# A change to a kernel

A Trainium2 kernel in raw Bass. Each change is traced through the code before it is run; then its result is given, and at the end why.

## The inputs

From the reference program:

~~~python
D_MODEL = 1024
BATCH = 1
SEQ = 512
DEPTH = 2
GRID_W = 64
CTX_LEN = 256
EPS = 1e-6
N_Q_HEADS = 8
N_KV_HEADS = 2
HEAD_DIM = 64
ATTN_WIDTH = N_Q_HEADS * HEAD_DIM
KV_WIDTH = N_KV_HEADS * HEAD_DIM
QKV_WIDTH = ATTN_WIDTH + 2 * KV_WIDTH
Q_BLOCK = 128
ROPE_THETA = 10000.0
CHUNK = 128
GMLP_GROUPS = 4
GMLP_WIDTH = D_MODEL // 4
CONV_WIDTH = D_MODEL // 4
CONV_K = 31
MIX_WIDTH = ATTN_WIDTH + GMLP_WIDTH + CONV_WIDTH
IN_WIDTH = QKV_WIDTH + 2 * GMLP_WIDTH + 2 * CONV_WIDTH
PEER_HEADS = 8
N_KEYS = 128
N_EXPERTS = N_KEYS * N_KEYS
PEER_TOPK = 16
PEER_QDIM = 256
PEER_TOKEN_BLOCK = 128
ALPHA = (2 * DEPTH) ** 0.25
BETA = (8 * DEPTH) ** -0.25
kernel_name = "hybrid_parallel_heads_peer_dit_block"
~~~

The reference program's inputs, by name, type and shape:

~~~text
x: float32 [1, 512, 1024]
c: float32 [1, 1024]
ctx: float32 [1, 256, 1024]
c_ctx: float32 [1024]
w_mod: float32 [2, 1024, 6144]
b_mod: float32 [2, 6144]
w_in: float32 [2, 1024, 1792]
q_norm_g: float32 [2, 64]
k_norm_g: float32 [2, 64]
gmlp_ln_g: float32 [2, 256]
gmlp_ln_b: float32 [2, 256]
gmlp_w_s: float32 [2, 4, 128, 128]
gmlp_b_s: float32 [2, 4, 128]
conv_w_dw: float32 [2, 31, 256]
conv_b_dw: float32 [2, 256]
conv_ln_g: float32 [2, 256]
conv_ln_b: float32 [2, 256]
conv_w_pw: float32 [2, 256, 256]
conv_b_pw: float32 [2, 256]
w_out: float32 [2, 1024, 1024]
ln1_g: float32 [2, 1024]
ln1_b: float32 [2, 1024]
ln2_g: float32 [2, 1024]
ln2_b: float32 [2, 1024]
peer_w_q: float32 [2, 1024, 2048]
peer_sub_keys: float32 [2, 8, 2, 128, 128]
peer_u: float32 [2, 16384, 1024]
peer_v: float32 [2, 16384, 1024]
~~~

## The kernel

This version passes the check below. Parts that the changes do not touch are left out, as marked.

~~~python
from contextlib import ExitStack
import concourse.bass as bass
from concourse import mybir
ALU = mybir.AluOpType
ACT = mybir.ActivationFunctionType
AX_X = mybir.AxisListType.X
F32 = mybir.dt.float32
U32 = mybir.dt.uint32
P = 128
D = 1024
KD = D // P
DEPTH = 2
LAT, CTXL = 512, 256
NLAT, NCTX = LAT // P, CTXL // P
NB = NLAT + NCTX
TOK = LAT + CTXL
EPS = 1e-6
HD = 64
# ... lines 19 to 26 left out
TAPS = 31
PAD = TAPS // 2
PH = 8
NK = 128
TOPK = 16
NEXP = NK * NK
SLOTS = PH * TOPK
# ... lines 34 to 36 left out
BW = 256
OUTC = D // BW
QC = 2 * PH * P // BW
MODS = 6
MG = 4
UR, VR = 6, 8
# ... lines 43 to 50 left out
BLOCKS = [NB, NLAT]
# ... lines 52 to 74 left out
def block_at(layer, place):
    return (place + NLAT) % NB if BLOCKS[layer] == NB else place
# ... lines 77 to 89 left out
class Stage:
    def __init__(self, kind, layer, members, pace, front, base):
        self.kind, self.layer, self.members, self.pace, self.front, self.base = kind, layer, members, pace, front, base
# ... lines 93 to 101 left out
        if kind in "IR":
# ... lines 103 to 109 left out
            g |= {"i_mm": m * n, "i_ev": m * n, "i_qr": q, "i_qn": q, "i_tu": len(self.items), "i_ta": len(self.act_items)}
            if self.full:
                g |= {k: n for k in ("i_vs", "i_vr", "i_vn", "i_yg", "i_gl")}
        if kind == "T":
            g = {"t_end": 1}
            self.slots = 16 if n == NLAT else 12
        if kind == "C":
            g = {k: n for k in ("c_ct", "c_cy", "c_st", "c_rt", "c_cn", "c_si", "c_tr", "c_se")} | {"c_pw": 2, "c_pe": 2}
        if kind == "K":
            g = {"sk_ld": 16, "sk_tr": 4, "sk_ev": 4}
        if kind == "D":
            g = {k: NQ * n for k in ("at_s", "at_max", "at_exp", "at_rcp", "at_nrm", "at_t", "at_tev", "at_pv", "at_oev")}
        if kind == "F":
# ... lines 123 to 129 stand in the diff
    def chunks(self):
        if self.kind == "M":
            return self.c1 - self.c0
        if self.kind in "IR":
            return len(self.kinds)
        return {"F": OUTC, "G": QC}.get(self.kind, 0)
    def plan(self):
        n = self.n
        at = {k: c * n for c, k in enumerate(self.kinds)}
# ... lines 139 to 152 left out
def program():
    base, every, chunks = {}, [], 0
    def one(spec, front):
# ... lines 156 to 159 left out
        for name, count in s.gives.items():
            base[name] = base.get(name, 0) + count
        every.append(s)
        return s
    def part(specs, front):
        return [tuple(one(x, front) for x in spec) if isinstance(spec[0], tuple) else one(spec, front) for spec in specs]
    front, beside = [], []
    for layer in range(DEPTH):
        front.append(part(FRONT[layer], True))
        beside.append(part(BESIDE[layer], False))
    return every, front, beside, base
# ... lines 171 to 177 stand in the diff
        self.earlier = [{n: sum(totals(k)[n] for k in range(layer)) for n in totals(0)} for layer in range(DEPTH)]
    def __getitem__(self, name):
        return self.sems[name]
    def at(self, layer, name, count):
        return self.sems[name], self.earlier[layer][name] + count
    def of(self, stage, name, count):
        return self.sems[name], stage.base.get(name, 0) + count
def build(nc, a, rope_cos, rope_sin, out, debug=None):
    with ExitStack() as ctx:
        def sb(name, shape, dt=F32):
            return ctx.enter_context(nc.sbuf_tensor(name, shape, dt))
        def sem(name):
            return ctx.enter_context(nc.semaphore(name))
        every, front, beside, _ = program()
# ... lines 192 to 203 left out
        ident = sb("ident", [P, P])
# ... lines 205 to 224 left out
        cin = sb("cin", [P, 2, LAT + 2 * PAD])
        QS_AT = 2 * KD * BW
        ROWS_AT = QS_AT + 2 * 3 * P
        LROWS_AT = ROWS_AT + 5 * D
        V_RING = LROWS_AT + 4 * D
        U_RING = V_RING + VR * D
        ARENA = U_RING + UR * D
        arena = sb("arena", [P, ARENA])
        PS = ctx.enter_context(nc.psum_tensor("PS", [P, 8, 512], F32))
        PSf = PS[:, :, :].rearrange("p b n -> p (b n)")
        modd = nc.dram_tensor("modd", (DEPTH, 2, 6 * D), F32).ap()
# ... lines 236 to 260 left out
        w2, qs, frows, lrows, vring, uring = carve(arena, 0, ARENA, [2, KD, BW], [2, 3 * P], [5, D], [4, D], [VR, D], [UR, D])
# ... lines 262 to 274 left out
        modst = hTl[:, :, :].rearrange("p k n -> p (k n)")[:, 0:MODS * BW].rearrange("p (g n) -> p g n", g=MODS)
        bias1, = carve(arena, ROWS_AT, LROWS_AT, [MODS, BW])
        def streams(q):
            return slice(WIN * q, WIN * q + 2)
# ... lines 279 to 297 left out
        def frow(s, i):
            if s.context or s.front:
                return lrows[:, i, :] if i < 4 else (row4 if s.context else row4_1)
            return frows[:, i, :]
# ... lines 302 to 333 left out
        S = Signals({n: sem(n) for n in names})
# ... lines 335 to 339 left out
        for s in every:
            for c in range(s.chunks()):
# ... lines 342 to 349 left out
                loads = 16
                if s.kind in "IR" and s.kinds[c][0] == "q":
                    loads = 64
                value = uses.get((kind, slot), 0) + loads
                uses[(kind, slot)] = value
                place_of[(s.chunk, c)] = (kind, nth, slot, value)
        def chunk_at(s, c):
            kind, _, slot, _ = place_of[(s.chunk, c)]
            return {"pre": wpre, "up": upre}[kind][slot] if kind != "w2" else w2[:, slot, :, :]
        def landed(kind, slot):
            return {"pre": s_wp, "up": s_up, "w2": s_w2}[kind][slot]
        def idle(s):
            for _ in range(s.members[0]):
# ... lines 363 to 368 stand in the diff
            return PS[:, 2:6, 0:KD], PS[:, 6, 0:GROUPS + 2 * (TAPS + 2)], PS[:, 7, :]
        def staged(parts, table, clock):
            for part in parts:
                group = [table[s.kind](s) for s in (part if isinstance(part, tuple) else (part,)) if s.kind != "W"]
                if not isinstance(part, tuple) and part.kind == "W":
                    while clock[0] < part.members[0]:
# ... lines 375 to 388 left out
        def earlier(eng, s, *names):
            for name in names:
                if s.base.get(name, 0):
                    eng.wait_ge(S[name], s.base[name])
        block = ctx.enter_context(nc.Block())
        @block.sync
        def _(sp):
# ... lines 396 to 404 left out
            def chunk(s, c):
# ... lines 406 to 408 left out
                if (kind, slot) in holder:
                    sp.wait_ge(*used(*holder[(kind, slot)]))
                holder[(kind, slot)] = (s, c)
                if s.kind == "M":
# ... lines 413 to 415 left out
                    sp.dma_start(flat_dst, w[:, 2 * part:2 * part + 2, :]).then_inc(ready, 16)
                    return
                if s.kind in "IR":
                    w = a["w_in"][s.layer]
                    k = s.kinds[c]
                    if k[0] == "q":
                        for j in range(2):
                            for g in range(NKV):
                                h = g * REP + 2 * int(k[1]) + j
                                part = slice((j * NKV + g) * HD, (j * NKV + g + 1) * HD)
                                sp.dma_start(dst[:, :, part], w[:, h * HD:(h + 1) * HD].rearrange("(k p) n -> p k n", p=P)).then_inc(ready, 16)
                        return
                    at = {"kv": AW, "u": QKV, "gv": QKV + GW, "a": QKV + 2 * GW, "g": QKV + 2 * GW + CW}[k]
                    sp.dma_start(dst, w[:, at:at + BW].rearrange("(k p) n -> p k n", p=P)).then_inc(ready, 16)
                    return
                src = (a["w_out"] if s.kind == "F" else a["peer_w_q"])[s.layer]
                sp.dma_start(dst, src[:, c * BW:(c + 1) * BW].rearrange("(k p) n -> p k n", p=P)).then_inc(ready, 16)
            def row(dst, src, done):
                sp.dma_start(dst, src.partition_broadcast(P)).then_inc(done, 16)
            def small_weights(s):
                l = s.layer
                ws, rows, bsr = raw0 if s.front else raw1
                for dst, src in ((rows[0:TAPS, :], a["conv_w_dw"][l]), (rows[TAPS:TAPS + 1, :], a["conv_b_dw"][l:l + 1, :]),
                                 (rows[TAPS + 1:TAPS + 2, :], a["conv_b_pw"][l:l + 1, :]), (bsr[0:GROUPS, :], a["gmlp_b_s"][l]),
                                 (ws, a["gmlp_w_s"][l].rearrange("g p q -> p g q")), (wpw, a["conv_w_pw"][l].rearrange("(k p) n -> p k n", p=P))):
                    sp.dma_start(dst, src).then_inc(S["lw_ld"], 16)
# ... lines 442 to 444 left out
            def bias_rows(s):
                if s.layer:
                    earlier(sp, s, "ph_h", "q_s")
                b = a["b_mod"][s.layer].rearrange("(g q n) -> q g n", g=MODS, q=4)
                for q in range(4):
                    sp.dma_start((bias1 if s.layer else bias0)[streams(q), :, :], b[q].partition_broadcast(2)).then_inc(S["b_ld"], 16)
            def store_mod(s):
                sp.wait_ge(*S.of(s, "m_ev", s.gives["m_ev"]))
                lo, hi = s.stored[0], s.stored[-1] + 1
                to = modd[s.layer].rearrange("s (g q n) -> q s g n", g=MODS, q=4)
                for q in range(4):
                    sp.dma_start(to[q][:, lo:hi, :], modst[streams(q), lo:hi, :]).then_inc(S["m_st"], 16)
                sp.wait_ge(*S.of(s, "m_st", s.gives["m_st"]))
            def mixer_rows(s):
# ... lines 459 to 464 stand in the diff
                    mod = {0: 2, 3: 4, 4: 3}.get(i)
                    src = a[("ln1_g", "ln1_b")[i - 1]][s.layer] if mod is None else modd[s.layer, stream, mod * D:(mod + 1) * D]
                    row(frow(s, i), src, S["f_rows"])
            def last_rows(layer):
                streams = 2 if BLOCKS[layer] == NB else 1
                for stream in range(streams):
                    row(lrows[:, stream, :], modd[layer, stream, 5 * D:6 * D], S["l_rows"])
                row(lrows[:, 2, :], a["ln2_g"][layer], S["l_rows"])
                row(lrows[:, 3, :], a["ln2_b"][layer], S["l_rows"])
            def sub_keys(s):
                sp.dma_start(sk, a["peer_sub_keys"][s.layer].rearrange("h s k d -> k (h s) d")).then_inc(S["sk_ld"], 16)
            def flat(parts):
                return [s for part in parts for s in (part if isinstance(part, tuple) else (part,))]
            k0, m0, l0, i0, d0, m1, t0, c0, m2, f0 = flat(front[0])
            g0 = beside[0][0]
            for c in range(WP):
                chunk(m0, c)
            bias_rows(m0)
# ... lines 483 to 486 left out
            chunk(i0, 0)
            small_weights(l0)
            for c in range(1, i0.chunks()):
# ... lines 490 to 503 left out
            for layer in range(DEPTH):
                todo = (flat(front[layer]) if layer else []) + flat(beside[layer][0 if layer else 1:])
                if layer:
                    sp.wait_ge(*S.at(layer - 1, "g_idx", PH * BLOCKS[layer - 1]))
                    sub_keys([s for s in todo if s.kind == "K"][0])
                for s in todo:
                    if s.kind == "L":
                        earlier(sp, s, "ph_h", "i_he", "i_qn")
                        small_weights(s)
                    if s.kind == "M":
                        bias_rows(s)
                    if s.kind == "F" and s.front:
                        sp.wait_ge(*S.at(layer - 1, "g_ud", SLOTS * BLOCKS[layer - 1]))
# ... lines 517 to 529 stand in the diff
                    if s.kind == "M":
                        store_mod(s)
            for t in range(NLAT):
                sp.wait_ge(*S.at(DEPTH - 1, "ep", t + 1))
                sp.dma_start(out[0, t * P:(t + 1) * P, :], X[:, t, :]).then_inc(s_out, 16)
            sp.wait_ge(s_out, 16 * NLAT)
        @block.gpsimd
        def _(pool):
# ... lines 538 to 540 left out
            ch(pool.iota(ident[:, :], [[1, P]], base=0, channel_multiplier=-1, allow_small_or_imprecise_dtypes=True))
            pool.iota(iota16[:, :], [[1, TOPK]], base=0, channel_multiplier=0, allow_small_or_imprecise_dtypes=True).then_inc(s_const, 1)
            pool.tensor_scalar(ident[:, :], ident[:, :], 0.0, None, ALU.is_equal).then_inc(s_const, 1)
            pool.memset(spread[:, :], 0.0).then_inc(s_const, 1)
            pool.memset(cin[:, :, :], 0.0).then_inc(s_cin, 1)
            pool.wait_ge(s_wp[0], 16)
            pool.dma_start(X[:, NLAT:NB, :], a["ctx"][0].rearrange("(b p) d -> p b d", p=P)).then_inc(s_loadc, 16)
            pool.wait_ge(S["lw_ev"], 1)
            pool.dma_start(X[:, 0:NLAT, :], a["x"][0].rearrange("(b p) d -> p b d", p=P)).then_inc(s_load0, 16)
            pool.dma_start(cosT[:, :, :, :].rearrange("p b a f -> p b (a f)"), rope_cos.rearrange("(b p) f -> p b f", p=P)).then_inc(s_load0, 16)
            pool.dma_start(sinT[:, :, :, :].rearrange("p b a f -> p b (a f)"), rope_sin.rearrange("(b p) f -> p b f", p=P)).then_inc(s_load0, 16)
            for layer in range(DEPTH):
# ... lines 553 to 565 left out
                def v_rows(g):
                    pair, half = divmod(g, 2)
                    pool.wait_ge(*S.at(layer, "g_ti", pair + 1))
                    for k in range(TOPK):
                        n = g * TOPK + k
                        if n >= VR:
                            pool.wait_ge(*S.at(layer, "g_vd", n - VR + 1))
# ... lines 573 to 592 left out
        def _(act):
            own = Chain(act, c_act)
            def copy(dst, src):
                return act.activation(dst, src, ACT.Copy)
            def root_of(dst, src, done, scale=1.0):
                return act.activation(dst, src, ACT.Sqrt, bias=eps[:, 0:1], scale=scale).then_inc(S[done], 1)
# ... lines 599 to 602 left out
            copy(order4[:, :].rearrange("p (q i) -> p q i", q=4), ident[:, :].rearrange("p (i q) -> p q i", q=4)).then_inc(s_order, 1)
            act.wait_ge(s_cin, 1)
            def small(s):
# ... lines 606 to 609 left out
                copy(modc[:, :, :, :, :].rearrange("p q a k s -> p q (a k s)"), columns).then_inc(S["lw_ev"], 1)
# ... lines 611 to 613 left out
                copy(cols[:, :], taps_at).then_inc(S["lw_ev"], 1)
                act.wait_ge(*S.of(s, "lw_tr", 3))
                copy(wsT, spatial.rearrange("p (g n) -> p g n", g=GROUPS)).then_inc(S["lw_ev"], 1)
                yield
            def projected(s):
                n, ta = s.n, [0]
                earlier(act, s, "t_end", "c_pe", "ph_h", "at_pv", "q_s", "i_tu", "m_st")
                def piece(f):
                    k, j = s.kinds[f // n], f % n
                    t, bank, dst = s.members[j], PS[:, 2 + f % 4, 0:BW], pj(s, s.kinds[f // n], j)
                    act.wait_ge(*S.of(s, "i_mm", f + 1))
                    if f == 0 and s.fresh:
                        act.wait_ge(*S.of(s, "i_tr", n))
                    if k == "kv" or k[0] == "q":
# ... lines 628 to 636 left out
                        ins.then_inc(S["i_ev"], 1)
                        act.wait_ge(*S.of(s, "i_ev", f + 1))
                        root_of(sq[:, j, at:at + heads], sq[:, j, at:at + heads], "i_qr", 1.0 / HD)
                    else:
                        how = {"a": ACT.Copy, "g": ACT.Sigmoid}.get(k, ACT.Gelu_apprx_tanh)
                        act.activation(dst, bank, how).then_inc(S["i_ev"], 1)
                def turned(r):
                    _, _, k, j = s.items[r]
                    t, bank = s.members[j], PS[:, 6 + r % 2, :]
                    act.wait_ge(*S.of(s, "i_tu", r + 1))
# ... lines 647 to 654 left out
                    ins.then_inc(S["i_ta"], 1)
                gv0 = s.first.get("gv")
                for i in range(s.begin, s.slots):
# ... lines 658 to 667 left out
                    if 0 <= i - 2 < n:
                        j, stream = i - 2, int(s.members[i - 2] >= NLAT)
# ... lines 670 to 675 left out
                        ins.then_inc(S["i_he"], 1)
# ... lines 677 to 689 left out
            def convolved(s):
                n = s.n
                _, cy, sT = conv(s)
                for i in range(n + 4):
                    if i < n:
                        act.wait_ge(*S.of(s, "c_ct", i + 1))
                        copy(cy[:, i, :], PS[:, 2 + i % 2, 0:CW]).then_inc(S["c_cy"], 1)
# ... lines 697 to 702 left out
                    if 0 <= i - 3 < n:
                        j = i - 3
                        act.wait_ge(*S.of(s, "c_tr", j + 1))
                        copy(sT[:, :, j * P:(j + 1) * P], PS[:, 4 + j % 2, 0:CW].rearrange("p (k n) -> p k n", k=2)).then_inc(S["c_se"], 1)
                    if i == n + 3:
                        for mo in range(2):
                            at = GROUPS + mo * (TAPS + 2) + TAPS + 1
                            act.wait_ge(*S.of(s, "c_pw", mo + 1))
                            dst = hTl[:, 6 + mo, s.members[0] * P:(s.members[0] + n) * P] if s.members[0] < NLAT else hTc[:, 6 + mo, :]
                            act.activation(dst, PS[:, 6 + mo, 0:n * P], ACT.Identity, bias=cols[:, at:at + 1]).then_inc(S["c_pe"], 1)
                    yield
            def keyed(s):
                for _ in range(6 if s.layer == 0 else 0):
                    yield
                for j in range(4):
                    act.wait_ge(*S.of(s, "sk_tr", j + 1))
                    copy(skT[:, 4 * j:4 * j + 4, :], PS[:, key_bank(s, j), :].rearrange("p (k n) -> p k n", k=4)).then_inc(S["sk_ev"], 1)
                yield
            def attention(s):
# ... lines 722 to 727 left out
                def exponential(u):
# ... lines 729 to 732 left out
                    act.activation(probs[:, u % 3, 0:nk], PSf[:, (2 + 2 * (u % 2)) * 512:(2 + 2 * (u % 2)) * 512 + nk], ACT.Exp,
                                   bias=tiny[:, col:col + 1], scale=SCALE, accum_out=tiny[:, 4 + col:5 + col]).then_inc(S["at_exp"], 1)
# ... lines 735 to 738 left out
                def turned(u):
                    act.wait_ge(*S.of(s, "at_t", u + 1))
                    if u >= 2:
                        act.wait_ge(*S.of(s, "at_pv", u - 1))
                    nk = keys(u)
                    copy(probsT[:, u % 2, 0:nk], PSf[:, 6 * 512:6 * 512 + nk]).then_inc(S["at_tev"], 1)
                def result(u):
                    t, h = units[u]
                    act.wait_ge(*S.of(s, "at_pv", u + 1))
                    half = slice((h % 2) * HD, (h % 2 + 1) * HD)
                    dst = hTl[half, h // 2, t * P:(t + 1) * P] if t < NLAT else hTc[half, h // 2, (t - NLAT) * P:(t - NLAT + 1) * P]
                    copy(dst, PS[half, 3 + 2 * (u % 2), 256:256 + P]).then_inc(S["at_oev"], 1)
                for i in range(count + 6):
                    if 0 <= i - 1 < count:
                        exponential(i - 1)
                    if 0 <= i - 2 < count:
                        scaled(i - 2)
                    if 0 <= i - 3 < count:
                        turned(i - 3)
                    if 0 <= i - 5 < count:
# ... lines 759 to 766 stand in the diff
                            act.wait_ge(*S.of(s, "f_stat", 2 * j + 1 + i - at))
                            root_of(sd[:, t:t + 1], mv[:, t, 1:2], "f_root")
                        if i == at + 3:
                            act.wait_ge(*S.of(s, "ph_tr", j + 1))
                            for half in range(2):
                                copy(hT(slice(4 * half, 4 * half + 4), t), PS[:, 6 + half, :].rearrange("p (k n) -> p k n", k=4)).then_inc(S["ph_hev"], 1)
                    yield
            def queried(s):
                n = s.n
                earlier(act, s, "m_ev", "i_qn")
                def one(hp):
                    act.wait_ge(*S.of(s, "q_mm", hp + 1))
                    if hp >= 2:
                        act.wait_ge(*S.of(s, "q_s", hp - 1))
                    copy(qs[:, hp % 2, 0:n * P], PS[:, 2 + hp % 2, 0:n * P]).then_inc(S["q_ev"], 1)
# ... lines 782 to 794 left out
            for layer in range(DEPTH):
# ... lines 796 to 809 left out
                def embed(pair, half):
                    if half == 0:
                        act.wait_ge(*S.at(layer, "g_wt", pair + 1))
                    if pair:
                        act.wait_ge(*S.at(layer, "g_vd", 2 * TOPK * (pair - 1) + TOPK * (half + 1)))
                    src = turned_w[:, pair % 2, :].rearrange("p (c i) -> p c i", c=4)
# ... lines 816 to 819 left out
                def y_out(p):
                    act.wait_ge(*S.at(layer, "g_vd", (p + 1) * SLOTS))
                    for j in range(2):
                        copy(H2[:, p % H2S, j * 512:(j + 1) * 512], PS[:, j, :]).then_inc(S["g_y"], 1)
                    for j in range(2):
                        act.wait_ge(*S.at(layer, "g_yp", 2 * p + j + 1))
                        copy(H2[:, p % H2S, j * 512:(j + 1) * 512], PS[:, j, :]).then_inc(S["g_yq"], 1)
                def close_root(p):
                    t = block_at(layer, p)
                    act.wait_ge(*S.at(layer, "l_stat", p + 1))
# ... lines 830 to 852 left out
                close_root(BLOCKS[layer] - 1)
                phase_end(act, 2 * layer + 2)
        @block.tensor
        def _(pe):
            def weights(s, c):
                kind, _, slot, value = place_of[(s.chunk, c)]
                pe.wait_ge(landed(kind, slot), value)
                return chunk_at(s, c)
# ... lines 861 to 867 stand in the diff
            def modulations(s):
                if not s.front:
                    psum_free(s)
                n, bank0 = s.c1 - s.c0, 0 if s.front else 2
                for c in range(n + 1):
                    if c < n:
                        w = weights(s, c).rearrange("p k n -> p (k n)").rearrange("p (k n) -> p k n", k=2)
                        g, part = divmod(c, MG)
                        if part == 0 and g >= 2:
                            pe.wait_ge(*S.of(s, "m_ev", g - 1))
                        elif c == 0 and s.front:
                            earlier(pe, s, "m_ev", "lw_ev")
# ... lines 880 to 885 left out
            def small(s):
                columns, taps_at, spatial = small_banks(s)
                ws, rows, bsr = raw0 if s.front else raw1
# ... lines 889 to 911 left out
            def projected(s):
                n = s.n
                def piece(f):
                    c, j = divmod(f, n)
                    w = weights(s, c)
                    pe.wait_ge(*S.of(s, "i_he", j + 1 if s.fresh else 0))
                    if f >= 4:
                        pe.wait_ge(*S.of(s, "i_ev", f - 3))
                    for k in range(KD):
                        mm = pe.matmul(PS[:, 2 + f % 4, 0:BW], hin(s, k, j), w[:, k, :], start=(k == 0), stop=(k == KD - 1))
                    mm.then_inc(S["i_mm"], 1)
                def turn(r):
                    _, _, k, j = s.items[r]
                    bank = PS[:, 6 + r % 2, :]
                    if r == 0:
                        pe.wait_ge(*S.of(s, "i_he", n if s.fresh else 0))
                    if r >= 2:
                        was = s.items[r - 2]
                        if was[2] == "gm":
                            pe.wait_ge(*S.of(s, "i_yg", was[3] + 1))
                        else:
                            pe.wait_ge(*S.of(s, "i_ta", s.act_items.index(was) + 1))
# ... lines 934 to 941 left out
                    else:
                        pe.wait_ge(*S.of(s, "i_yg" if k == "yt" else "i_gl", j + 1))
                        src = pj(s, "u" if k == "yt" else "a", j)
                        for c in range(2):
                            ins = pe.transpose(bank[:, c * P:(c + 1) * P], src[:, c * P:(c + 1) * P], ident[:, :])
                    ins.then_inc(S["i_tu"], 1)
                for i in range(s.begin, s.slots):
                    if i == max(2, s.begin):
                        psum_free(s)
                    if 0 <= i - 2 < n:
                        j = i - 2
                        pe.wait_ge(*S.of(s, "i_h", j + 1))
                        if j:
                            pe.wait_ge(*S.of(s, "i_he", j))
# ... lines 956 to 967 left out
            def convolved(s):
# ... lines 969 to 971 left out
                pe.wait_ge(*S.of(s, "t_end", 0))
                for i in range(n + 4):
                    if i < n:
                        if i >= 2:
                            pe.wait_ge(*S.of(s, "c_cy", i - 1))
# ... lines 977 to 979 left out
                    if 0 <= i - 3 < n:
                        j = i - 3
                        pe.wait_ge(*S.of(s, "c_si", j + 1))
                        if j >= 2:
                            pe.wait_ge(*S.of(s, "c_se", j - 1))
# ... lines 985 to 987 left out
                    if i == n + 3:
                        pe.wait_ge(*S.of(s, "c_se", n))
                        for mo in range(2):
                            for k in range(2):
                                mm = pe.matmul(PS[:, 6 + mo, 0:n * P], wpw[:, k, mo * P:(mo + 1) * P], sT[:, k, 0:n * P], start=(k == 0), stop=(k == 1))
                            mm.then_inc(S["c_pw"], 1)
                    yield
            def keyed(s):
# ... lines 996 to 998 left out
                for hp in range(2 * PH):
                    if s.layer and hp >= PH and hp % 4 == 0:
                        pe.wait_ge(*S.of(s, "sk_ev", hp // 4 - 1))
# ... lines 1002 to 1005 left out
            def attention(s):
# ... lines 1007 to 1010 left out
                def scores(u):
                    t, h = units[u]
                    g, j = h // REP, h % REP
                    if u >= 2:
                        pe.wait_ge(*S.of(s, "at_exp", u - 1))
# ... lines 1016 to 1021 left out
                def turn(u):
                    pe.wait_ge(*S.of(s, "at_nrm", u + 1))
                    if u >= 1:
                        pe.wait_ge(*S.of(s, "at_tev", u))
# ... lines 1026 to 1028 left out
                def values(u, busy):
                    t, h = units[u]
                    g = h // REP
                    pe.wait_ge(*S.of(s, "at_tev", u + 1))
                    if u >= 2:
                        pe.wait_ge(*S.of(s, "at_oev", u - 1))
                    if busy:
                        pe.wait_ge(*S.of(s, "at_exp", u + 3))
# ... lines 1037 to 1040 left out
                    mm.then_inc(S["at_pv"], 1)
# ... lines 1042 to 1049 left out
            def mixed(s):
                n = s.n
                psum_free(s)
                def piece(f):
                    c, j = divmod(f, n)
                    t = block_at(s.layer, s.members[j])
                    w = weights(s, c)
                    if f >= 4:
                        pe.wait_ge(*S.of(s, "fo_ev", f - 3))
# ... lines 1059 to 1070 stand in the diff
                                tr = pe.transpose(PS[:, 6 + k // 4, (k % 4) * P:(k % 4 + 1) * P], H2[:, p % H2S, k * P:(k + 1) * P], ident[:, :])
                            tr.then_inc(S["ph_tr"], 1)
                    yield
            def queried(s):
                n = s.n
                t0 = block_at(s.layer, s.members[0])
                psum_free(s)
                def tokens(k):
                    if t0 < NLAT:
                        return hTl[:, k, t0 * P:(t0 + n) * P]
                    return hTc[:, k, (t0 - NLAT) * P:(t0 - NLAT + n) * P]
                def queries(hp):
                    w = weights(s, hp // 2)
                    if hp >= 2:
                        pe.wait_ge(*S.of(s, "q_ev", hp - 1))
# ... lines 1086 to 1088 left out
                def key_scores(hp):
                    pe.wait_ge(*S.of(s, "q_ev", hp + 1))
                    if hp >= 4:
                        pe.wait_ge(*S.of(s, "q_tk", hp - 3))
                    for j in range(n):
                        mm = pe.matmul(PS[:, 4 + hp % 4, j * P:(j + 1) * P], qs[:, hp % 2, j * P:(j + 1) * P], skT[:, hp, :], start=True, stop=True)
                    mm.then_inc(S["q_s"], 1)
# ... lines 1096 to 1112 left out
            for layer in range(DEPTH):
# ... lines 1114 to 1118 left out
                def sums(g, eighth):
                    pair, half = divmod(g, 2)
# ... lines 1121 to 1127 left out
                    for j in range(2):
                        for c, slot in slots:
# ... lines 1130 to 1132 left out
                            if j == 1:
                                mm.then_inc(S["g_vd"], 1)
                def reorder(p):
                    for j in range(2):
                        pe.wait_ge(*S.at(layer, "g_y", 2 * (p + 1)))
                        pe.matmul(PS[:, j, :], order4[:, :], H2[:, p % H2S, j * 512:(j + 1) * 512], start=True, stop=True).then_inc(S["g_yp"], 1)
# ... lines 1139 to 1141 left out
                for g in range(heads + LAG):
                    clock[0] = g
                    if g >= LAG + PH and g % PH == LAG:
                        pe.wait_ge(*S.at(layer, "g_yq", 2 * ((g - LAG) // PH)))
# ... lines 1146 to 1155 left out
        def _(dve):
# ... lines 1157 to 1172 left out
            def modulations(s):
# ... lines 1174 to 1176 left out
                for i in range(n + 1):
                    if i >= 1 and i % MG == 0:
                        g = i // MG - 1
                        at = s.c0 // MG + g
                        if g == 0:
                            dve.wait_ge(S["b_ld"], 64 * (s.layer + 1))
# ... lines 1183 to 1185 left out
                        ins.then_inc(S["m_ev"], 1)
# ... lines 1187 to 1197 left out
            def projected(s):
                n, at = s.n, s.first
                if s.layer == 0:
                    dve.wait_ge(*((s_loadc, 16) if s.front else (s_load0, 48)))
                def turned_heads(k, j):
# ... lines 1203 to 1206 left out
                    src = pj(s, k, j)[:, 0:heads * HD]
# ... lines 1208 to 1231 left out
                for i in range(s.begin, s.slots):
# ... lines 1233 to 1242 left out
                    if s.full:
                        if 0 <= i - 5 - at["gv"] < n:
                            j = i - 5 - at["gv"]
                            dve.wait_ge(*S.of(s, "i_ev", at["gv"] + j + 1))
# ... lines 1247 to 1256 left out
                        if 0 <= i - 8 - at["gv"] < n:
                            j = i - 8 - at["gv"]
                            r = [x[2:] for x in s.items].index(("gm", j))
                            dve.wait_ge(*S.of(s, "i_tu", r + 1))
# ... lines 1261 to 1263 left out
                            ins.then_inc(S["i_yg"], 1)
                        if 0 <= i - 5 - at["g"] < n:
                            j = i - 5 - at["g"]
                            x = pj(s, "a", j)
                            dve.wait_ge(*S.of(s, "i_ev", at["g"] + j + 1))
                            dve.tensor_tensor(x, x, pj(s, "g", j), ALU.mult).then_inc(S["i_gl"], 1)
                    yield
            def taps(s):
# ... lines 1272 to 1279 left out
                for i in range(s.slots):
                    for tap, c in todo[i * share:(i + 1) * share]:
                        src, acc = cin[:, c, t0 + tap:t0 + tap + n], cacc[:, c, 0:n]
# ... lines 1283 to 1289 left out
                        if (tap, c) == todo[-1]:
                            ins.then_inc(S["t_end"], 1)
# ... lines 1292 to 1294 left out
            def convolved(s):
                n = s.n
                cy = conv(s)[1]
                for i in range(n + 4):
                    if 0 <= i - 1 < n:
                        j = i - 1
                        dve.wait_ge(*S.of(s, "c_cy", j + 1))
# ... lines 1302 to 1316 left out
            def attention(s):
                units = [(t, h) for t in s.members for h in range(NQ)]
                count = len(units)
                def maximum(u):
                    nk = len(keys_of(units[u][0])) * P
                    dve.wait_ge(*S.of(s, "at_s", u + 1))
                    if u >= 4:
                        dve.wait_ge(*S.of(s, "at_exp", u - 3))
# ... lines 1325 to 1329 left out
                def reciprocal(u):
                    dve.wait_ge(*S.of(s, "at_exp", u + 1))
# ... lines 1332 to 1339 left out
            def mixed(s):
# ... lines 1341 to 1347 left out
                    tell(dve.tensor_tensor(tmp, PS[:, 2 + f % 4, 0:BW], frow(s, 0)[:, cs], ALU.mult), s, "fo_ev", f + 1)
                    ch(dve.scalar_tensor_tensor(X[:, t, cs], X[:, t, cs], ALPHA, tmp, ALU.mult, ALU.add))
                def gained(j, p):
# ... lines 1351 to 1353 left out
                    ch(dve.scalar_tensor_tensor(X[:, t, :], X[:, t, :], mv[:, t, 0:1], frow(s, 1), ALU.subtract, ALU.mult))
                    ch(dve.scalar_tensor_tensor(X[:, t, :], X[:, t, :], rstd[:, t:t + 1], frow(s, 2), ALU.mult, ALU.add))
                    tell(statistics(t), s, "f_stat", 2 * j + 2)
                def expert_input(j, p):
                    assert p < H2S or p - H2S in left[s.layer], (s.layer, p)
                    t, h = block_at(s.layer, p), H2[:, p % H2S, :]
                    dve.wait_ge(*S.of(s, "f_root", 2 * j + 2))
                    ch(dve.reciprocal(rstd[:, t:t + 1], sd[:, t:t + 1]))
                    ch(dve.scalar_tensor_tensor(h, X[:, t, :], mv[:, t, 0:1], frow(s, 3), ALU.subtract, ALU.mult))
                    tell(dve.scalar_tensor_tensor(h, h, rstd[:, t:t + 1], frow(s, 4), ALU.mult, ALU.add), s, "ph_h", j + 1)
# ... lines 1364 to 1370 stand in the diff
                    for j, p in enumerate(s.members):
                        at = settled_at(s, j)
                        if i == at:
                            tell(statistics(block_at(s.layer, p)), s, "f_stat", 2 * j + 1)
                        if i == at + 1:
                            gained(j, p)
                        if i == at + 2:
                            expert_input(j, p)
                    yield
            def queried(s):
                n = s.n
                def top_keys(hp):
                    dve.wait_ge(*S.of(s, "q_s", hp + 1))
                    for j, p in enumerate(s.members):
                        assert p < TKS or p - TKS in emptied[s.layer], (s.layer, p)
                        src = PS[:, 4 + hp % 4, j * P:(j + 1) * P]
# ... lines 1387 to 1409 left out
            for layer in range(DEPTH):
# ... lines 1411 to 1419 left out
                def best_pieces(g):
# ... lines 1421 to 1455 left out
                    if h % 2:
                        pair = g // 2
                        if pair >= TKS:
                            dve.wait_ge(*S.at(layer, "g_vd", 2 * TOPK * (pair - TKS + 1)))
# ... lines 1460 to 1478 left out
                        pair = g // 2
                        dve.wait_ge(*S.at(layer, "g_w", g + 1))
                        if pair >= 2:
                            dve.wait_ge(*S.at(layer, "g_e", 2 * (pair - 1)))
                        dve.transpose(turned_w[:, pair % 2, :], wgt[:, (h - 1) * TOPK:(h + 1) * TOPK]).then_inc(S["g_wt"], 1)
                def leave(p):
# ... lines 1485 to 1491 stand in the diff
                    statistics(t).then_inc(S["l_stat"], 1)
                    left[layer].add(p)
                def settle(p):
                    t = block_at(layer, p)
                    dve.wait_ge(*S.at(layer, "l_root", p + 1))
                    ch(dve.reciprocal(rstd[:, t:t + 1], sd[:, t:t + 1]))
                    ch(dve.scalar_tensor_tensor(X[:, t, :], X[:, t, :], mv[:, t, 0:1], lrows[:, 2, :], ALU.subtract, ALU.mult))
                    dve.scalar_tensor_tensor(X[:, t, :], X[:, t, :], rstd[:, t:t + 1], lrows[:, 3, :], ALU.mult, ALU.add).then_inc(S["ep"], 1)
                    dve.wait_ge(*S.at(layer, "ep", p + 1))
# ... lines 1501 to 1530 left out
def rope_tables():
    import numpy as np
    grid = 64
    half = HD // 4
# ... lines 1535 to 1558 left out
~~~

## The check

Each version is built for the chip and then run in the instruction-level simulator with its race detector on. The run must end, and the outputs must be finite and agree with the reference within bounds. A version can fail by a data race, a semaphore race, a deadlock, NaN or inf, wrong values, a read of memory that it has not written, or a refusal by the build. The simulator fills memory that was never written with NaN and refuses most reads of bytes that still belong to an earlier tile.

## Change 1, to the kernel above

~~~diff
--- before.py
+++ after.py
@@ -123,7 +123,11 @@
             g = {"fo_mm": OUTC * n, "fo_ev": OUTC * n, "f_stat": 2 * n, "f_root": 2 * n, "ph_h": n, "ph_tr": n, "ph_hev": 2 * n}
             self.context = layer == 0 and members[0] < NCTX
             self.loads = not self.context or members[0] == 0
-            g["f_rows"] = 80 if self.loads else 0
+            self.spreads = self.loads and not front
+            self.closing = layer == 0 and members[0] == 2 or layer == 1 and members[0] == 1
+            self.rows = (5 + (4 - layer if self.closing else 0)) if self.loads else 0
+            g["f_rows"] = 16 * self.rows
+            g |= {"f_bm": 2 * self.rows, "f_bc": 2 * self.rows} if self.spreads else {}
         if kind == "G":
             g = {k: 2 * PH for k in ("q_mm", "q_ev", "q_s", "q_tk")}
         self.gives = g
@@ -171,7 +175,7 @@
 def totals(layer):
     n = BLOCKS[layer]
     return {"g_idx": PH * n, "g_ud": SLOTS * n, "g_gel": PH * n, "g_w": PH * n, "g_best": PH * n, "g_ti": PAIRS * n, "g_wt": PAIRS * n, "g_e": PH * n,
-            "g_vd": SLOTS * n, "g_y": 2 * n, "g_yp": 2 * n, "g_yq": 2 * n, "l_stat": n, "l_root": n, "ep": n, "l_rows": 64 if n == NB else 48}
+            "g_vd": SLOTS * n, "g_y": 2 * n, "g_yp": 2 * n, "g_yq": 2 * n, "l_stat": n, "l_root": n, "ep": n}
 class Signals:
     def __init__(self, sems):
         self.sems = sems
@@ -363,6 +367,14 @@
                 yield
         def key_bank(s, j):
             return j % 2 if s.layer else 4 + j
+        def thin_rows(i0, i1):
+            return cin[i0:i1, :, PAD:PAD + LAT]
+        def wide_row(s, i):
+            return frow(s, i) if i < 5 else lrows[:, i - 5 + int(s.layer and i > 5), :]
+        def rows_in(s, i):
+            if not s.spreads:
+                return ()
+            return {0: (0,), 1: (1,), 2: (3,), 3: (2,), 4: (4,), 5: (5, 6), 6: (7, 8)}.get(i, ())
         def small_banks(s):
             if s.front:
                 return PS[:, 0:4, 0:KD], PS[:, 0, P:P + GROUPS + 2 * (TAPS + 2)], PS[:, 1, :]
@@ -459,6 +471,35 @@
                 if s.front:
                     earlier(sp, s, "i_tu", "i_mm", "ph_h")
                 else:
+                    earlier(sp, s, "t_end", "f_bm")
+                stream = int(block_at(s.layer, s.members[0]) >= NLAT)
+                mods, gains = {0: (stream, 2), 3: (stream, 4), 4: (stream, 3), 5: (0, 5)}, {1: "ln1_g", 2: "ln1_b"}
+                if s.layer == 0:
+                    mods[6] = (1, 5)
+                gains |= {s.rows - 2: "ln2_g", s.rows - 1: "ln2_b"} if s.closing else {}
+                for i in range(s.rows):
+                    src = a[gains[i]][s.layer:s.layer + 1, :] if i in gains else modd[s.layer, mods[i][0]:mods[i][0] + 1, mods[i][1] * D:(mods[i][1] + 1) * D]
+                    if s.front:
+                        row(frow(s, i), src[0], S["f_rows"])
+                    else:
+                        sp.dma_start(thin_rows(i, i + 1), src.rearrange("o (h n) -> o h n", h=2)).then_inc(S["f_rows"], 16)
+            def bias_rows(s):
+                if s.layer:
+                    earlier(sp, s, "ph_h", "q_s")
+                b = a["b_mod"][s.layer].rearrange("(g q n) -> q g n", g=MODS, q=4)
+                for q in range(4):
+                    sp.dma_start((bias1 if s.layer else bias0)[streams(q), :, :], b[q].partition_broadcast(2)).then_inc(S["b_ld"], 16)
+            def store_mod(s):
+                sp.wait_ge(*S.of(s, "m_ev", s.gives["m_ev"]))
+                lo, hi = s.stored[0], s.stored[-1] + 1
+                to = modd[s.layer].rearrange("s (g q n) -> q s g n", g=MODS, q=4)
+                for q in range(4):
+                    sp.dma_start(to[q][:, lo:hi, :], modst[streams(q), lo:hi, :]).then_inc(S["m_st"], 16)
+                sp.wait_ge(*S.of(s, "m_st", s.gives["m_st"]))
+            def mixer_rows(s):
+                if s.front:
+                    earlier(sp, s, "i_tu", "i_mm", "ph_h")
+                else:
                     earlier(sp, s, "at_pv", "ph_h", "c_pe", "i_tu")
                 stream = int(block_at(s.layer, s.members[0]) >= NLAT)
                 for i in range(5):
@@ -517,13 +558,10 @@
                     for c in range(s.chunks()):
                         if s.kind == "F" and c == OUTC - 1 and s.front:
                             sp.wait_ge(*S.at(layer - 1, "g_vd", SLOTS * BLOCKS[layer - 1]))
-                        if s.kind == "F" and c == 2 and not s.front:
+                        if s.kind == "F" and c == 0 and not s.front:
                             if s.loads:
                                 mixer_rows(s)
                         chunk(s, c)
-                    if s.kind == "F" and not s.front and s.members[0] == (1 if layer else 2):
-                        earlier(sp, s, "c_pe", "ph_h")
-                        last_rows(layer)
                     if s.kind == "F" and s.front:
                         sp.wait_ge(*S.at(layer - 1, "ep", BLOCKS[layer - 1]))
                         mixer_rows(s)
@@ -759,8 +797,16 @@
                         result(i - 5)
                     yield
             def mixed(s):
-                n = s.n
+                n, spread_rows = s.n, 0
+                if s.spreads:
+                    earlier(act, s, "c_pw", "at_pv", "ph_h", "i_tu")
                 for i in range(mixed_slots(s)):
+                    for r in rows_in(s, i):
+                        if r < s.rows:
+                            for half in range(2):
+                                spread_rows += 1
+                                act.wait_ge(*S.of(s, "f_bm", spread_rows))
+                                copy(wide_row(s, r)[:, half * 512:(half + 1) * 512], PS[:, 6 + half, :]).then_inc(S["f_bc"], 1)
                     for j, p in enumerate(s.members):
                         t, at = block_at(s.layer, p), settled_at(s, j)
                         if i in (at, at + 1):
@@ -861,7 +907,7 @@
             def psum_free(s):
                 if not s.front:
                     earlier(pe, s, "lw_ev")
-                earlier(pe, s, "m_ev", "i_he", "i_ev", "i_ta", "i_yg", "c_cy", "c_se", "c_pe", "sk_ev", "at_exp", "at_tev", "at_oev", "fo_ev", "ph_hev", "q_ev", "q_tk")
+                earlier(pe, s, "m_ev", "i_he", "i_ev", "i_ta", "i_yg", "c_cy", "c_se", "c_pe", "sk_ev", "at_exp", "at_tev", "at_oev", "fo_ev", "ph_hev", "f_bc", "q_ev", "q_tk")
             pe.wait_ge(s_const, 3)
             pe.wait_ge(s_order, 1)
             pe.wait_ge(s_cond, 1)
@@ -1059,12 +1105,25 @@
                     for k in range(KD):
                         mm = pe.matmul(PS[:, 2 + f % 4, 0:BW], hT(k, t), w[:, k, :], start=(k == 0), stop=(k == KD - 1))
                     mm.then_inc(S["fo_mm"], 1)
+                spread_rows = 0
                 for i in range(mixed_slots(s)):
+                    for r in rows_in(s, i):
+                        if r < s.rows:
+                            if spread_rows == 0:
+                                pe.wait_ge(*S.of(s, "f_rows", 16 * s.rows))
+                            for half in range(2):
+                                if spread_rows >= 2:
+                                    pe.wait_ge(*S.of(s, "f_bc", spread_rows - 1))
+                                pe.matmul(PS[:, 6 + half, :], ident[0:s.rows, r:r + 1].to_broadcast([s.rows, P]), thin_rows(0, s.rows)[:, half, :],
+                                          start=True, stop=True).then_inc(S["f_bm"], 1)
+                                spread_rows += 1
                     if i < OUTC * n:
                         piece(i)
                     for j, p in enumerate(s.members):
                         if i == settled_at(s, j) + 3:
                             pe.wait_ge(*S.of(s, "ph_h", j + 1))
+                            if s.spreads:
+                                pe.wait_ge(*S.of(s, "f_bc", 2 * s.rows))
                             if j:
                                 pe.wait_ge(*S.of(s, "ph_hev", 2 * j))
                             for k in range(KD):
@@ -1364,7 +1423,10 @@
                 earlier(dve, s, "q_s")
                 for i in range(mixed_slots(s)):
                     if i == 1 and s.loads:
-                        dve.wait_ge(*S.of(s, "f_rows", 80))
+                        dve.wait_ge(*(S.of(s, "f_bc", 2) if s.spreads else S.of(s, "f_rows", 80)))
+                    if i == 5 and s.loads:
+                        if s.spreads:
+                            dve.wait_ge(*S.of(s, "f_bc", 10))
                         ch(dve.tensor_scalar(frow(s, 3), frow(s, 3), 1.0, None, ALU.add))
                     if 0 <= i - 1 < OUTC * n:
                         piece(i - 1)
@@ -1485,7 +1547,8 @@
                     t, y = block_at(layer, p), H2[:, p % H2S, :]
                     s = int(t >= NLAT)
                     if p == 0:
-                        dve.wait_ge(*S.at(layer, "l_rows", totals(layer)["l_rows"]))
+                        closing = [s for s in every if s.kind == "F" and s.layer == layer and s.closing][0]
+                        dve.wait_ge(*S.of(closing, "f_bc", 2 * closing.rows))
                     dve.wait_ge(*S.at(layer, "g_yq", 2 * (p + 1)))
                     ch(dve.tensor_tensor(y, y, lrows[:, s, :], ALU.mult))
                     ch(dve.scalar_tensor_tensor(X[:, t, :], X[:, t, :], ALPHA, y, ALU.mult, ALU.add))
~~~

### Trace

1. The hunks in order.
- `Stage` F: adds `spreads`, `closing` and `rows`. `f_rows` becomes `16 * self.rows`, and the counters `f_bm` and `f_bc` are added.
- `totals`: drops `l_rows`.
- Helpers: `thin_rows` (partitions i0:i1 of `cin`), `wide_row` (a frow or `lrows`) and `rows_in` (a slot-to-rows map).
- Sync, `mixer_rows` region: 29 inserted lines, holding the body of a row loader, then `def bias_rows`, `def store_mod` and another `def mixer_rows(s)` head.
- Sync, main loop: `mixer_rows` moves from chunk 2 to chunk 0, and the call of `last_rows` goes.
- ACT `mixed`: copies banks 6 and 7 into wide rows and increments `f_bc`.
- PE `psum_free`: also waits on `f_bc`.
- PE `mixed`: rank-`rows` matmuls into banks 6 and 7, which increment `f_bm`.
- DVE `mixed`: waits on `f_bc` 2 and 10, with the +1.0 on frow 3 moved to slot 5.
- DVE `leave`: waits on the closing stage's `f_bc`.

2. Stage counts. For an F stage that loads, `self.rows = 5 + (4 - layer if self.closing else 0)`. The layer 0 stage with `members[0] == 2` is not context (`members[0] < NCTX` is 2 < 2, false), so it loads and has rows = 9 and `f_rows` = 144. If it is not front it also gives `f_bm` 18 and `f_bc` 18. In layer 1 the closing stage has `members[0] == 1`, rows 8 and `f_rows` 128. The removed calls of `last_rows` ran on non-front F stages with just these members, so the closing stages are beside stages and spread.

3. Helper indices. `cin[i0:i1, :, PAD:PAD + LAT]` has 2 x 512 elements per partition, one row of D = 1024. `wide_row` in layer 0 maps rows 5, 6, 7, 8 to `lrows` 0, 1, 2, 3. In layer 1 it maps row 5 to 0, row 6 to 2 and row 7 to 3, which agrees with `leave` and `settle`. `rows_in` at slots 0 to 6 names 0, 1, 3, 2, 4, (5, 6), (7, 8), which is nine rows. The map closes.

4. The sync hunk needs its text assembled. After the change, the scope holds a first `def mixer_rows(s)` whose else branch reads `earlier(sp, s, "t_end", "f_bm")` and whose loop is `for i in range(s.rows)`, with the thin DMA to `thin_rows(i, i + 1)`. Then come `def bias_rows(s)`, `def store_mod(s)` and `def mixer_rows(s)`, whose body continues in the unchanged context: `earlier(sp, s, "at_pv", "ph_h", "c_pe", "i_tu")`, `for i in range(5):`, `row(frow(s, i), src, S["f_rows"])`. The hunk header (6 to 35 lines) confirms that the old lines remain.

5. Which definition runs? Both are functions of one name in one Python scope, and every printed call comes later in that scope. The second definition replaces the first. The repeated `bias_rows` and `store_mod` equal their originals, so those change nothing. The effective `mixer_rows` is the old loader: five broadcast DMAs into `frow(s, i)`, adding 5 x 16 = 80 to `f_rows`. The thin DMAs into `cin` are never issued.

6. Front F stages: `spreads` is false, rows is 5, `f_rows` is 80. The old loader delivers 80 into the same frows, and DVE at slot 1 waits for 80 of the stage. This case balances.

7. The layer 0 closing stage, at slot 0 on PE: `rows_in` gives (0,), 0 < 9, `spread_rows == 0`, so `pe.wait_ge(*S.of(s, "f_rows", 16 * s.rows))` waits for base + 144. Sync at `c == 0` runs the effective `mixer_rows`, which brings base + 80. With f0's 80 as base, for example, the wait is for 224 and the semaphore stands at 160. The shortfall is 64, and any base gives the same shortfall.

8. Could a later increment fill the 64? The removed `last_rows` incremented `l_rows`, not `f_rows`. The only other printed source is a later F stage's `mixer_rows`. If that stage is beside, sync first runs `earlier(sp, s, "at_pv", "ph_h", ...)`, whose `ph_h` base includes the closing stage's members. If it is the layer 1 front stage, sync is behind `g_ud` and `ep` of layer 0. `ph_h` comes from DVE's `expert_input`, in the same `mixed`, after its slot 1.

9. Does DVE reach `ph_h` without PE? At slot 1 it runs `dve.wait_ge(*S.of(s, "f_bc", 2))`. `f_bc` comes only from ACT after `act.wait_ge(*S.of(s, "f_bm", spread_rows))`, and `f_bm` comes only from the PE matmuls behind the `f_rows` wait. The PE queue is in order and its wait stands before `piece(0)`, so `fo_mm` does not come either. The cycle is PE waits for sync's `f_rows`, sync's next rows wait for DVE's `ph_h`, DVE waits for ACT's `f_bc`, ACT waits for PE's `f_bm`. `ep` of layer 0 needs `leave(0)`, which waits on this stage's `f_bc` too, so that way out is shut.

10. Could another failure come earlier? The effective loader runs at chunk 0 but keeps its waits for `at_pv`, `ph_h`, `c_pe` and `i_tu` from all earlier stages, so the frows it overwrites are as free as at chunk 2. Holding chunk 0 back until those waits pass is harmless, since they count only earlier stages. A non-closing spreading stage before the closing one would have its 80 met and then multiply rows of `cin` that hold convolution input. That gives wrong finite data, but the run would still stop at the closing stage before any output is stored.

11. The new operands: the stationary operand is `ident[0:9, r:r+1].to_broadcast([9, 128])` and the moving operand is 9 partitions by 512 fp32. Each output is one full 2 KiB bank, which the Trainium skill gives as the matmul limit. Both inputs are in SBUF and start at partition 0. ACT reads PSUM and writes SBUF, which that engine may do. `cin` was memset over the whole tile, so nothing is unwritten. `f_bm` and `f_bc` enter `gives`, and whether `names` picks them up is on a left-out line. No refusal shows in the printed lines.

12. Forecast. The row loader that fills `cin` and counts 16 per row is shadowed by the old one. The first closing F stage asks for 144 where 80 arrive, and every path to a further increment passes through the stalled stage. The stall does not depend on the schedule, so a hang in layer 0's beside work is expected ahead of any wrong value reaching an output.

Verdict before the run: it deadlocks (chance of passing: 2 in 100).

### Result

The version deadlocked.

~~~text
DeadlockException: Deadlock detected!
simulate(): machine quiescent with 52 timeline(s) still parked — deadlock:
  core 0 I-11827: parked on SemWait { wait: SyncWait { sync_type: semaphore, id: 214, ant_name: Some("f_bm"), wait_mode: sem_ge_imm, wait_value: Some(1), wait_reg: None }, receive_overhead_ns: 8 }
  core 0 I-16431: parked on SemWait { wait: SyncWait { sync_type: semaphore, id: 209, ant_name: Some("f_rows"), wait_mode: sem_ge_imm, wait_value: Some(224), wait_reg: None }, receive_overhead_ns: 29 }
[cut]
~~~

## Why change 1 failed

Another version passed the same check. Against the failing version:

~~~diff
--- before.py
+++ after.py
@@ -483,35 +483,6 @@
                         row(frow(s, i), src[0], S["f_rows"])
                     else:
                         sp.dma_start(thin_rows(i, i + 1), src.rearrange("o (h n) -> o h n", h=2)).then_inc(S["f_rows"], 16)
-            def bias_rows(s):
-                if s.layer:
-                    earlier(sp, s, "ph_h", "q_s")
-                b = a["b_mod"][s.layer].rearrange("(g q n) -> q g n", g=MODS, q=4)
-                for q in range(4):
-                    sp.dma_start((bias1 if s.layer else bias0)[streams(q), :, :], b[q].partition_broadcast(2)).then_inc(S["b_ld"], 16)
-            def store_mod(s):
-                sp.wait_ge(*S.of(s, "m_ev", s.gives["m_ev"]))
-                lo, hi = s.stored[0], s.stored[-1] + 1
-                to = modd[s.layer].rearrange("s (g q n) -> q s g n", g=MODS, q=4)
-                for q in range(4):
-                    sp.dma_start(to[q][:, lo:hi, :], modst[streams(q), lo:hi, :]).then_inc(S["m_st"], 16)
-                sp.wait_ge(*S.of(s, "m_st", s.gives["m_st"]))
-            def mixer_rows(s):
-                if s.front:
-                    earlier(sp, s, "i_tu", "i_mm", "ph_h")
-                else:
-                    earlier(sp, s, "at_pv", "ph_h", "c_pe", "i_tu")
-                stream = int(block_at(s.layer, s.members[0]) >= NLAT)
-                for i in range(5):
-                    mod = {0: 2, 3: 4, 4: 3}.get(i)
-                    src = a[("ln1_g", "ln1_b")[i - 1]][s.layer] if mod is None else modd[s.layer, stream, mod * D:(mod + 1) * D]
-                    row(frow(s, i), src, S["f_rows"])
-            def last_rows(layer):
-                streams = 2 if BLOCKS[layer] == NB else 1
-                for stream in range(streams):
-                    row(lrows[:, stream, :], modd[layer, stream, 5 * D:6 * D], S["l_rows"])
-                row(lrows[:, 2, :], a["ln2_g"][layer], S["l_rows"])
-                row(lrows[:, 3, :], a["ln2_b"][layer], S["l_rows"])
             def sub_keys(s):
                 sp.dma_start(sk, a["peer_sub_keys"][s.layer].rearrange("h s k d -> k (h s) d")).then_inc(S["sk_ld"], 16)
             def flat(parts):
~~~

The inserted block leaves `mixer_rows` defined twice in one Python scope. The second definition, `for i in range(5):` with `row(frow(s, i), src, S["f_rows"])`, replaces the first, so the thin-row DMAs into `cin` are never issued and each loading F stage adds 5 x 16 = 80 to `f_rows`. PE waits for `16 * s.rows`. For the layer 0 closing stage rows is 9, so it needs 144 more; after f0's 80 that is 224, the value in the message, while the semaphore can reach only 160. No `f_bm` is then issued, so ACT parks on `f_bm` >= 1, which also shows that no earlier stage had spread. DVE waits on `f_bc` 2, `ph_h` and `ep` stop, and sync issues no further `f_rows` loads.

The repair deletes the second `mixer_rows`, along with the repeated `bias_rows`, `store_mod` and the uncalled `last_rows`. The nine thin loads then run and give 144, so it cures the cause. The deciding rule is Python's rebinding of a name plus the count in the code.

A chip would be expected to hang too: the debugging page names an unsatisfiable semaphore wait as a cause of hangs. That run is not run.

The trace in hindsight. The forecast was right. Steps 4, 5 and 7 decided it: the shadowed loader and 80 against 144, with 224 exactly as reported. Step 4's "The hunk header (6 to 35 lines) confirms that the old lines remain" is sound for the head, whose loop body is context. Step 1's "29 inserted lines" recounts to 29. Step 10's "A non-closing spreading stage before the closing one" was left open; the message settles it, since `f_bm` is parked at 1, so none came before. Step 11 left `names` open; the message shows an `f_bm` semaphore, and `f_bc` must be in it too, since the code looks up `S["f_bc"]` while the kernel is built and this version reached the simulator. The ring in steps 8 and 9 is likely, since the cut message shows only ACT's and PE's waits.

To carry over. When a diff inserts a rewritten function beside old text, check whether a later definition of the same name in that scope still wins, then match each new wait value with the increments of the definition that actually runs.
